# A change to a kernel

A Trainium2 kernel in raw Bass. Each change is traced through the code before it is run; then its result is given, and at the end why.

## The inputs

From the reference program:

~~~python
D_MODEL = 1024
BATCH = 1
SEQ = 512
DEPTH = 1
D_MIX = D_MODEL
D_LRU = D_MIX // 2
D_CONV = D_MIX - D_LRU
LRU_HEADS = 8
LRU_HEAD_DIM = D_LRU // LRU_HEADS
LRU_CONV_WIDTH = 4
LRU_C = 8.0
LRU_A_MIN = 0.9
LRU_A_MAX = 0.999
CONV_GROUPS = 8
CONV_GROUP_DIM = D_CONV // CONV_GROUPS
CONF_KERNEL = 31
PEER_HEADS = 8
PEER_N_KEYS = 128
PEER_N_EXPERTS = PEER_N_KEYS ** 2
PEER_D_QUERY = 256
PEER_HALF = PEER_D_QUERY // 2
PEER_TOPK = 16
PEER_BLOCK = 128
EPS = 1e-6
DEPTH_2 = 2
N_A_LAYERS = DEPTH_2 // 2
N_B_LAYERS = DEPTH_2 - N_A_LAYERS
MEM_TOKENS = 256
D_FF = 2816
HEAD_DIM = 64
MEM_HEADS = 4
MEM_WIDTH = MEM_HEADS * HEAD_DIM
MLSTM_HEADS = 4
MLSTM_HEAD_DIM = 192
MLSTM_WIDTH = MLSTM_HEADS * MLSTM_HEAD_DIM
MLSTM_CHUNK = 128
CONV_WIDTH = 4
DILATED_GROUPS = ((128, 1), (512, 4), (2048, 16))
HEADS_PER_GROUP = 4
N_DIL_HEADS = HEADS_PER_GROUP * len(DILATED_GROUPS)
DIL_WIDTH = N_DIL_HEADS * HEAD_DIM
A_IN_WIDTH = 4 * MLSTM_WIDTH + 2 * MLSTM_HEADS + MEM_WIDTH
def setup_inputs(seed=0):
    out = dict(first_inputs(seed))
    for name, value in second_inputs(seed + 1).items():
        if name != "x":
            out[name + "_2"] = value
    return out
def setup_inputs(seed=0):
    import zlib
    import numpy as np
    out = dict(_drawn_inputs(seed))
    spreads = {}
    factors = {'lru_b_rg': 6.167,
     'lru_b_ig': 5.49,
     'beta_lru': 3.066,
     'beta_conv': 2.846,
     'ffn1_norm_2': 4.884,
     'ffn2_norm_2': 5.554,
     'mix_norm_2': 4.38,
     'mem_norm_2': 8.0,
     'mem_q_norm_2': 8.0,
     'mem_k_norm_2': 8.0,
     'a_h_norm_2': 5.69,
     'b_q_norm_2': 8.0,
     'kv_norm_2': 8.0,
     'kv_k_norm_2': 8.0,
     'rel_bias_2': 3.005}
    for name, (base, spread) in spreads.items():
        noise = np.random.default_rng([zlib.crc32(name.encode()), seed]).standard_normal(out[name].shape)
        drawn = base * np.exp(spread * noise) if base else spread * noise
        out[name] = __import__('jax').numpy.asarray(drawn.astype(out[name].dtype))
    for name, factor in factors.items():
        out[name] = (out[name] * factor).astype(out[name].dtype)
    return out
~~~

## The kernel

This version passes the check below. Parts that the changes do not touch are left out, as marked.

~~~python
import itertools
from contextlib import ExitStack
import concourse.bass as bass
import numpy as np
from concourse import mybir
FP = mybir.dt.float32
FR = mybir.dt.float32r
HF = mybir.dt.float16
U32 = mybir.dt.uint32
ALU = mybir.AluOpType
ACT = mybir.ActivationFunctionType
AX = mybir.AxisListType.X
P = 128
T = 512
D = 1024
DC = D // P
TT = T // P
# ... lines 18 to 22 left out
HEADS, KEYS, TOPK = 8, 128, 16
HP = 2 * HEADS
# ... lines 25 to 27 left out
FC = FF // P
MEM_T, MEM_HEADS, HD = 256, 4, 64
LAYERS = 2
# ... lines 31 to 35 left out
DIL_HEADS, DIL_PER_GROUP = 12, 4
DIL_W = DIL_HEADS * HD
DILATIONS = ((128, 1), (512, 4), (2048, 16))
BUCKETS, MAX_DISTANCE = 32, 2048
# ... lines 40 to 46 left out
SLOTS = 4
PANEL = DC * P
# ... lines 49 to 54 left out
    at = 0
# ... lines 56 to 65 left out
IDENT, ONES, BLOCK, COUNT = 0, P, 2 * P, 3 * P
CONST_COLUMNS = 4 * P
TOEP = T + P
# ... lines 69 to 77 left out
        self.sum = self.tensor("residual_squares", T)
        self.square = self.tensor("square", 2, T)
        self.const = self.tensor("constants", CONST_COLUMNS)
        self.vec = self.tensor("vectors", VEC_COLUMNS)
        self.banks = ctx.enter_context(nc.psum_tensor("banks", [P, 8, T], FP))
        self.bank = [self.banks[:, b, :] for b in range(8)]
# ... lines 84 to 96 left out
        self.eps = EPS
        self.hidden = self.sem("hidden_ready")
        self.vector_order = Order(self.sem("vector_order"))
# ... lines 100 to 102 left out
    def sem(self, name):
        if name not in self.sems:
            self.sems[name] = self.ctx.enter_context(self.nc.semaphore(name))
            self.reached[name] = 0
        return self.sems[name]
    def v(self, name, column=0):
        at = VEC[name] + column
        return self.vec[:, at:at + 1]
class Space:
    def __init__(self, m, ctx, name, floats):
        self.m, self.floats, self.at = m, floats, 0
        m.spaces += 1
        self.region = m.tensor(f"{name}_space{m.spaces}", floats, ctx=ctx)
    def cut(self, at, *dims):
        n = int(np.prod(dims))
        assert at + n <= self.floats, (at, dims)
        flat = self.region[:, at:at + n]
        if len(dims) == 1:
            return flat
        if len(dims) == 2:
            return flat.rearrange("p (a b) -> p a b", a=dims[0])
        return flat.rearrange("p (a b c) -> p a b c", a=dims[0], b=dims[1])
    def take(self, *dims):
        view = self.cut(self.at, *dims)
        self.at += int(np.prod(dims))
        return view
class Scratch:
    def __init__(self, space, at):
        self.space, self.at = space, at
    def cut(self, at, *dims):
        return self.space.cut(self.at + at, *dims)
class Count:
    def __init__(self, m, name, total):
        self.sem, self.base = m.sem(name), m.reached[name] if name in m.reached else 0
        m.reached[name] = self.base + total
class Order:
    def __init__(self, sem):
        self.sem, self.n = sem, 0
    def step(self, eng, ins):
        ins.then_inc(self.sem, 1)
        self.n += 1
        eng.wait_ge(self.sem, self.n)
# ... lines 145 to 152 left out
def load_panel(m, sp, p, s, source, width=PANEL):
# ... lines 154 to 167 left out
def split_low(m, pool, n, widths=(PANEL,)):
    first = m.panels
    body = len(widths) * SLOTS if len(widths) > 1 else SLOTS
    with pool.Fori(0, n // body) as i:
        for k in range(body):
            s, width = k % SLOTS, widths[k % len(widths)]
            split_low_panel(m, pool, i * body + (first + k), s, width)
def split_low_panel(m, pool, p, s, width=PANEL):
    for ready, done, at in ((m.half_high, m.half_low, slice(0, HALF)), (m.high, m.low, slice(HALF, width))):
        pool.wait_ge(ready, p + 1)
        m.nc.gpsimd.tensor_tensor(m.w_lo[:, s % PARTS, at], m.ring[:, s, at], m.w_hi[:, s % PARTS, at].bitcast(FP),
                                  ALU.subtract).then_inc(done, 1)
def part_products(m, pe, at, out, s, chunks, hi, lo, first, last, ready=None):
# ... lines 181 to 195 left out
        ins = m.nc.tensor.matmul(out, w_lo, hi(c), start=False, stop=(last and c == chunks - 1))
# ... lines 197 to 211 left out
    first, fill0 = m.panels, m.fills // SLOTS
# ... lines 213 to 221 left out
    sq = m.sum if c == 0 else m.square[:, c % 2, :]
# ... lines 223 to 245 left out
        def _(pe):
            pe.sem_inc(m.used, PARTS)
            pe.sem_inc(m.half_used, PARTS)
            pe.sem_inc(m.hidden, 2)
            for b in range(SLOTS):
                pe.sem_inc(m.bank_free[b], 1)
def rms(m, src, dst, gain, chunks, width, scratch=None, residual=False):
    nc = m.nc
    sums = 1 if residual else chunks
    squared = Count(m, "norm_squared", 0 if residual else chunks)
    summed = Count(m, "norm_summed", sums)
    rooted = Count(m, "norm_rooted", 1)
    scaled = Count(m, "norm_scaled", chunks)
# ... lines 259 to 261 left out
        space = scratch or Space(m, ctx, "norm", 10 * width)
        sq, out = space.cut(0, 4, width), space.cut(0, 8, width)
        root, inv = space.cut(8 * width, width), space.cut(9 * width, width)
# ... lines 265 to 281 left out
            def _(pe):
                if residual:
                    nc.tensor.matmul(total[:, 0:width], m.const[:, ONES:ONES + P], m.sum[:, :],
                                     start=True, stop=True).then_inc(summed.sem, 1)
                for c in range(0 if residual else chunks):
                    pe.wait_ge(squared.sem, squared.base + c + 1)
                    nc.tensor.matmul(total[:, 0:width], m.const[:, ONES:ONES + P], sq[:, c % 4, :],
                                     start=(c == 0), stop=(c == chunks - 1)).then_inc(summed.sem, 1)
            @block.gpsimd
            def _(pool):
                if not callable(dst):
                    input_low(m, pool, nc.gpsimd, range(0, chunks, 2), lambda c: out[:, c, :], dst, high)
# ... lines 294 to 322 left out
    def __init__(self, m):
        self.m = m
        self.summed = Count(m, "scale_summed", 1)
        self.rooted = Count(m, "scale_rooted", 1)
# ... lines 327 to 340 left out
    def __init__(self, m, gain, hi, lo):
        self.m, self.gain, self.hi, self.lo = m, gain, hi, lo
        self.fresh = Count(m, "residual_fresh", DC)
        self.high = Count(m, "next_high", DC)
# ... lines 345 to 350 left out
    def split_low(self, dve, c):
        dve.wait_ge(self.high.sem, self.high.base + c + 1)
        self.m.nc.vector.scalar_tensor_tensor(out=self.lo(c), in0=self.m.x[:, c, :], scalar=self.gain(c),
                                              in1=self.hi(c).bitcast(FP), op0=ALU.mult, op1=ALU.subtract)
# ... lines 355 to 362 left out
    first, turn0 = m.panels, m.panels // SLOTS
    with nc.Block() as block:
        @block.sync
        def _(sp):
            weight_panels(m, sp, dram, DC, ahead)
        @block.gpsimd
        def _(pool):
            split_low(m, pool, DC)
        @block.scalar
        def _(act):
            for c in range(DC):
                split_next(m, act, turn0 + c // SLOTS, c % SLOTS)
                if then and c:
                    then.split_high(act, c - 1)
            if then:
                then.split_high(act, DC - 1)
        @block.tensor
        def _(pe):
            panel_products(m, pe, DC)
# ... lines 382 to 399 left out
        space = Space(m, ctx, "hybrid", 29904)
# ... lines 401 to 417 left out
def hybrid_branches(m, io, space, ahead, then):
    nc = m.nc
    C4 = LRU_C4
    take = space.take
# ... lines 422 to 428 left out
    root = take(2 * C4, T)
# ... lines 430 to 435 left out
    sq = take(C4, T)
# ... lines 437 to 439 left out
    inv = decay
    part = root[:, C4:C4 + 2, :]
    V = m.v
# ... lines 443 to 446 left out
    first, out_first = m.panels, m.panels + 4 * C4
# ... lines 448 to 452 left out
    side = m.sem("mix_side_loaded")
# ... lines 454 to 456 left out
    scale = RowScale(m)
    scaled = m.sem("mix_in_scaled")
# ... lines 459 to 469 left out
    squared = m.sem("gln_squared")
    summed = m.sem("gln_summed")
    rooted = m.sem("gln_rooted")
    normed = m.sem("gln_scaled")
# ... lines 474 to 483 left out
        def _(sp):
            sp.dma_start(gate_w, io["lru_gates"]).then_inc(side, 16)
            weight_panels(m, sp, io["w_in"], IN, panels_ahead(io["w_out"]))
            m.panels += IN
            weight_panels(m, sp, io["w_out"], OUT, ahead)
            m.panels -= IN
            sp.wait_ge(side, 16)
        @block.gpsimd
        def _(pool):
            split_low(m, pool, IN)
            pool.wait_ge(loaded, 32)
            for k in range(PE_TAPS):
                if k >= DIAGS:
                    pool.wait_ge(diag_used, k - DIAGS + 1)
                nc.gpsimd.tensor_scalar(diag[:, k % DIAGS, :], m.const[:, IDENT:IDENT + P],
                                        V("conf_w", k), None, ALU.mult).then_inc(diag_ready, 1)
            m.panels += IN
            split_low(m, pool, OUT)
            m.panels -= IN
# ... lines 503 to 859 left out
GATHERED = 128
DENSE = T - GATHERED
COPIES = P // GATHERED
# ... lines 863 to 867 left out
PARKED = (ROUTE_PANELS + SPREAD_PANELS + LATE_PANELS) // EXPERT_GROUP
ROWS = 4
# ... lines 870 to 872 left out
def panels_ahead(dram, at=0, widths=(PANEL,) * SLOTS):
# ... lines 874 to 881 left out
def route(m, io, found):
    nc = m.nc
    first = m.panels
    u_first = first + HP
    U = ROUTE_PANELS
    side = m.sem("route_keys_loaded")
    q_ready = m.sem("route_q_ready")
    s_done = m.sem("route_scores_done")
    scale = RowScale(m)
# ... lines 891 to 895 left out
    stored = [m.sem(f"parked_stored{s}") for s in range(SLOTS)]
    NEVER = -3.0e38
    with ExitStack() as ctx:
        space = Space(m, ctx, "route", 26112 - SLOTS * GATHERED)
        take = space.take
        q = take(HP, T)
        keys = take(HP, KEYS)
# ... lines 903 to 906 left out
        hot = s2.rearrange("p (h a) (b k) -> p (h a b) k", a=1, k=TOPK)
# ... lines 908 to 919 left out
            def _(sp):
                sp.dma_start(keys, io["keys"]).then_inc(side, 16)
                weight_panels(m, sp, io["w_q"], HP, panels_ahead(io["experts"]))
                with sp.Fori(0, U // SLOTS) as i:
                    for k in range(SLOTS):
                        load_panel(m, sp, i * SLOTS + (u_first + SLOTS + k), k, panel(io["experts"], i * SLOTS + SLOTS + k))
                        sp.wait_ge(activated, i * SLOTS + k + 1)
                        sp.dma_start(panel(io["parked"], i * SLOTS + k, DENSE), buffers[:, k, :]).then_inc(stored[k], 16)
                sp.wait_ge(side, 16)
            @block.gpsimd
            def _(pool):
                for k in range(SLOTS):
                    pool.sem_inc(stored[k], 16)
                split_low(m, pool, HP + U)
# ... lines 934 to 1037 left out
def spread_gates(m, io, found, picked):
    nc = m.nc
    first, turn0, fill0 = m.panels, m.panels // SLOTS, m.fills // SLOTS
    U0 = ROUTE_PANELS
    U = SPREAD_PANELS
# ... lines 1043 to 1048 left out
    stored = [m.sem(f"parked_stored{s}") for s in range(SLOTS)]
    rows_ready = m.sem("spread_rows_ready")
    done = m.sem("spread_products")
# ... lines 1052 to 1060 left out
    with ExitStack() as ctx:
        space = Space(m, ctx, "spread", 2 * KEYS * SPREAD_T + SLOTS * DENSE + TT * HEADS + KEYS)
# ... lines 1063 to 1079 left out
        with nc.Block() as block:
            @block.vector
            def _(dve):
# ... lines 1083 to 1090 left out
                own = found[0:GATHERED, 0, :]
# ... lines 1092 to 1124 left out
            def _(pool):
                for h in range(2):
                    pool.sem_inc(gate_stored[h], 16)
                split_low(m, pool, U)
# ... lines 1129 to 1223 left out
class Picked:
    def __init__(self, m, ctx):
        self.expert = m.tensor("picked_experts", PICKS, dt=U32, ctx=ctx)
        self.gate = m.tensor("picked_gates", PICKS, ctx=ctx)
# ... lines 1228 to 1240 left out
        self.copied = m.sem("picked_copied")
# ... lines 1242 to 1252 left out
def use_rows(m, dve, picked, step):
    for k in range(PICKS):
        halves = picked.rows[:, k % ROWS, :].rearrange("p (w a n) -> p w a n", w=2, a=2)
# ... lines 1256 to 1274 left out
def parked_experts(m, io, picked):
    nc = m.nc
    E = EXPERT_GROUP
    U = LATE_PANELS
    U0 = ROUTE_PANELS + SPREAD_PANELS
    u_first, u_turn = m.panels, (m.panels - U0) // SLOTS
    first, turn0, fill0 = m.panels + U, (m.panels + U) // SLOTS, (m.fills + U) // SLOTS
    N = PARKED * E
    activated = m.sem("parked_activated")
    stored = [m.sem(f"parked_stored{s}") for s in range(SLOTS)]
# ... lines 1285 to 1289 left out
    with ExitStack() as ctx:
        space = Space(m, ctx, "parked", 2 * E * DENSE + (2 + SLOTS) * DENSE)
# ... lines 1292 to 1308 left out
        with nc.Block() as block:
            @block.sync
            def _(sp):
# ... lines 1312 to 1319 left out
                def load(g, c):
                    load_panel(m, sp, g * E + (first + SLOTS + c), c % SLOTS, panel(io["experts"], g * E + (N + SLOTS + c)))
# ... lines 1322 to 1342 left out
            def _(pool):
                pool.wait_ge(picked.turned, 1)
                for k in range(U + N):
                    split_low_panel(m, pool, u_first + k, k % SLOTS)
                    fetch_rows(m, pool, io, picked, k)
            @block.scalar
            def _(act):
                for k in range(U):
                    activate(m, act, buffers, (u_first + k) // SLOTS, k % SLOTS, u_turn, activated, stored)
                    weigh_rows(m, act, picked, k)
                for k in range(N):
                    split_next(m, act, turn0 + k // SLOTS, k % SLOTS)
                    weigh_rows(m, act, picked, U + k)
# ... lines 1356 to 1374 left out
            def _(dve):
# ... lines 1376 to 1380 left out
                own = lambda part: part[:, :, 0:GATHERED].bitcast(FP).unsqueeze(2).to_broadcast([P, DC, COPIES, GATHERED])
# ... lines 1382 to 1406 left out
def experts(m, io, picked, ahead):
# ... lines 1408 to 1410 left out
    first, turn0, fill0 = m.panels, m.panels // SLOTS, m.fills // SLOTS
# ... lines 1412 to 1418 left out
    with ExitStack() as ctx:
        space = Space(m, ctx, "experts", E * DENSE + (SLOTS + 2) * DENSE)
# ... lines 1421 to 1429 left out
        squared = m.sem("expert_squared")
# ... lines 1431 to 1457 left out
            def _(pool):
                for k in range(GROUPS * 2 * E):
                    split_low_panel(m, pool, first + k, k % SLOTS)
                    fetch_rows(m, pool, io, picked, step0 + k)
# ... lines 1462 to 1574 left out
class NormedScale:
    def __init__(self, m):
        self.m = m
        self.summed = Count(m, "normed_summed", 2)
        self.outer = Count(m, "normed_outer", 1)
        self.rooted = Count(m, "normed_rooted", 2)
    def sums(self, pe):
        m = self.m
        for bank, total in ((m.bank[6], m.sum[:, :]), (m.bank[7], m.square[:, 0, :])):
            m.nc.tensor.matmul(bank[:, :], m.const[:, ONES:ONES + P], total, start=True, stop=True)\
                .then_inc(self.summed.sem, 1)
    def root(self, act):
# ... lines 1587 to 1593 left out
        m, vec, order = self.m, self.m.nc.vector, self.m.vector_order
# ... lines 1595 to 1597 left out
        vec.scalar_tensor_tensor(out=total, in0=m.bank[7][:, :], scalar=1.0 / D, in1=total, op0=ALU.mult, op1=ALU.add)\
# ... lines 1599 to 1606 left out
def swiglu(m, gate_w, up_w, down_w, ahead, source, scale=RowScale, then=None, in_place=False):
    nc = m.nc
    run = m.panels
    first, turn0, fill0 = m.panels, m.panels // SLOTS, m.fills // SLOTS
    down, down_fill0 = first + 2 * FC, fill0 + 2 * FC // SLOTS
    DOWN = 3 * DC
    scaled = Count(m, "hidden_scaled", FC)
# ... lines 1614 to 1617 left out
    scale = scale and scale(m)
    stored = m.sem("result_stored")
    result = Count(m, "result_ready", 0 if then else DC)
    INSIDE = DC if in_place else 0
    with ExitStack() as ctx:
# ... lines 1623 to 1625 left out
        at = lambda t, f: t[:, bass.ds(f, 1), :].rearrange("p o t -> p (o t)")
        def place(f):
            return (m.n_hi[:, f, :], m.n_lo[:, f, :]) if f < INSIDE else (hi[:, f - INSIDE, :], lo[:, f - INSIDE, :])
        with nc.Block() as block:
# ... lines 1630 to 1646 left out
            def _(pool):
                split_low(m, pool, 2 * FC)
                m.panels += 2 * FC
                split_low(m, pool, DOWN, DOWN_WIDTHS)
                m.panels -= 2 * FC
# ... lines 1652 to 1685 left out
            def _(dve):
# ... lines 1687 to 1714 left out
                for c in range(DC):
# ... lines 1716 to 1724 left out
                    dve.sem_inc(m.bank_free[c % 4], 1)
# ... lines 1726 to 1729 left out
def head_rms(m, src, dst, gain, chunks, width, scratch):
    nc = m.nc
    sq = scratch.cut(0, 4, width)
    root = scratch.cut(4 * width, 4, width)
    squared = Count(m, "head_squared", chunks)
    summed = Count(m, "head_summed", chunks)
    rooted = Count(m, "head_rooted", chunks)
    scaled = Count(m, "head_scaled", chunks)
    with nc.Block() as block:
        @block.scalar
        def _(act):
            def roots(c):
                act.wait_ge(summed.sem, summed.base + c + 1)
                nc.scalar.activation(root[:, c % 4, :], m.bank[4 + c % 4][:, 0:width], ACT.Sqrt, bias=m.eps,
                                     scale=1.0 / HD).then_inc(rooted.sem, 1)
            for c in range(chunks):
                if c >= 4:
                    act.wait_ge(scaled.sem, scaled.base + c - 3)
                nc.scalar.activation(sq[:, c % 4, :], src(c), ACT.Square).then_inc(squared.sem, 1)
                if c >= 1:
                    roots(c - 1)
            roots(chunks - 1)
        @block.tensor
        def _(pe):
            for c in range(chunks):
                pe.wait_ge(squared.sem, squared.base + c + 1)
                if c >= 4:
                    pe.wait_ge(rooted.sem, rooted.base + c - 3)
                nc.tensor.matmul(m.bank[4 + c % 4][:, 0:width], m.const[:, BLOCK:BLOCK + P], sq[:, c % 4, :],
                                 start=True, stop=True).then_inc(summed.sem, 1)
        @block.vector
        def _(dve):
            for c in range(chunks):
                dve.wait_ge(rooted.sem, rooted.base + c + 1)
                m.vector_order.step(dve, nc.vector.reciprocal(root[:, c % 4, :], root[:, c % 4, :]))
                nc.vector.scalar_tensor_tensor(out=dst(c), in0=src(c), scalar=gain(c), in1=root[:, c % 4, :],
                                               op0=ALU.mult, op1=ALU.mult).then_inc(scaled.sem, 1)
def memory_keys_values(m, io, contexts):
    nc = m.nc
# ... lines 1769 to 1827 stand in the diff
        self.scale = scale or (lambda t: ATT_SCALE)
        self.q, self.k, self.value, self.span = q, k, value, span
        self.bias, self.group, self.chunk, self.off = bias, group, chunk, off
def memory_heads(q, memory, first_group, first_chunk, scale=None):
    keys, values = memory
    heads = []
    for h in range(MEM_HEADS):
        c, off = h // 2, HD * (h % 2)
        heads.append(Head(q=lambda t, c=c, off=off: q[off:off + HD, c, t * P:(t + 1) * P],
                          k=lambda a, b, c=c, off=off: keys[off:off + HD, c, a * P:b * P],
                          value=lambda s, h=h: values[:, s, h * HD:(h + 1) * HD],
                          span=lambda t: (0, MEM_T // P), bias=None, group=first_group + h,
                          chunk=first_chunk + c, off=off, scale=scale and scale(h)))
    return heads
def attention(m, heads, space, bunches):
    nc = m.nc
    H = len(heads)
    units = [(t, bunch) for t in range(TT) for bunch in bunches]
    U = len(units)
    at = [0] + list(itertools.accumulate(len(bunch) for _, bunch in units))
    N = at[U]
# ... lines 1849 to 1857 left out
    W = max(len(bunch) for bunch in bunches)
    top, negtop = space.take(4, W), space.take(4, W)
    den, inv = space.take(4, W), space.take(4, W)
    s_done = Count(m, "att_scores_done", N)
    s_read = Count(m, "att_scores_read", N)
    top_ready = Count(m, "att_top_ready", U)
    exp_done = Count(m, "att_exp_done", U)
    p_ready = Count(m, "att_weights_ready", N)
    turned = Count(m, "att_weights_turned", N)
# ... lines 1867 to 1870 left out
    def own(bunch):
# ... lines 1872 to 1885 left out
    with nc.Block() as block:
# ... lines 1887 to 1925 left out
        def _(dve):
            order = m.vector_order
            def read(g):
# ... lines 1929 to 2008 left out
SECOND_SEL, SECOND_MASK = 0, ML_HEADS * P
SECOND_HOT = SECOND_MASK + P
SECOND_COLUMNS = SECOND_HOT + TOEP
def turn_values(m, pe, act, values_t, values, chunks, turned, read):
    for j in range(chunks):
        bank = m.bank[4 + j % 4]
# ... lines 2015 to 2027 left out
    at = {0: 0, 1: P, 2: 5 * HD, 3: 7 * HD, 4: 9 * HD, 5: 12 * HD}
    return at[full], at[c] + p0
def turn_value(m, pe, act, values_t, values, c, turned, read):
    bank = m.bank[4 + c % 4]
# ... lines 2032 to 2040 left out
        at = value_columns(0 if c == 1 else 2)[1]
        m.nc.scalar.activation(values[:, :, at:at + HD], src[:, :, 0:HD], ACT.Copy)
        ins = m.nc.scalar.activation(values[:, :, at + P:at + P + HD], src[:, :, HD:P], ACT.Copy)
    else:
        at = value_columns(ML_FULL.index(c))[0]
        ins = m.nc.scalar.activation(values[:, :, at:at + P], src, ACT.Copy)
    ins.then_inc(read.sem, 1)
def mlstm_cell(m, io, memory, space, ahead):
    nc = m.nc
    take = space.take
    PAD = T + 4
    QK = 2 * ML_CHUNKS
    C = ML_CHUNKS
# ... lines 2054 to 2064 left out
    second = take(SECOND_HOT)
# ... lines 2066 to 2069 left out
    root = [space.cut(values_t_at + TT * T + T, T), space.cut(C * T + TT * T + T, T)]
    cell = space.cut(0, C, T)
    sq = m.square
    neg_m = [rows[:, h, :] for h in range(ML_HEADS)]
    guard = [rows[:, ML_HEADS + h, :] for h in range(ML_HEADS)]
    first, fill0 = m.panels, m.fills // SLOTS
    side = m.sem("ml_side_loaded")
# ... lines 2077 to 2093 left out
    scale = RowScale(m)
# ... lines 2095 to 2097 left out
        def _(sp):
            sp.dma_start(second, io["second"][:, 0:SECOND_HOT]).then_inc(side, 16)
            weight_panels(m, sp, io["a_w_in"], IN, ahead)
            sp.wait_ge(side, 16)
        @block.gpsimd
        def _(pool):
            split_low(m, pool, IN)
# ... lines 2105 to 2245 left out
                    ins = vec.scalar_tensor_tensor(out=qm[:, k, :], in0=qm[:, k, :], scalar=m.v("mem_q", 0),
                                                   in1=qm_root[:, k, :], op0=ALU.mult, op1=ALU.mult)
# ... lines 2248 to 2258 left out
    summed = m.sem("ml_cell_sums")
    squared = m.sem("ml_squared")
# ... lines 2261 to 2263 left out
    rooted = m.sem("ml_norm_rooted")
    scaled = m.sem("ml_scaled")
# ... lines 2266 to 2270 left out
    with nc.Block() as block:
# ... lines 2272 to 2310 left out
        def _(pool):
            def low(c):
                pool.wait_ge(high, c + 1)
                nc.gpsimd.tensor_tensor(m.n_lo[:, c, :], cell[:, c, :], m.n_hi[:, c, :].bitcast(FP), ALU.subtract)
            for h in range(H):
                if h >= 2:
                    pool.wait_ge(exps, (h - 1) * TT)
                nc.gpsimd.tensor_tensor(sets[h % 2][1], neg_m[h].rearrange("p (s t) -> p s t", s=TT),
                                        mask.unsqueeze(1).to_broadcast([P, TT, P]), ALU.add).then_inc(negated, 1)
            for c in range(4):
                low(c)
        @block.scalar
        def _(act):
            def exponents(h):
                w, diag = sets[h % 2]
                act.wait_ge(negated, h + 1)
                for sb in range(TT):
                    bias = ccol[:, sb, h:h + 1]
# ... lines 2329 to 2338 left out
            def norm_root(h):
                act.wait_ge(total, h + 1)
                if h >= 2:
                    act.wait_ge(scaled, h - 1)
                nc.scalar.activation(root[h % 2], m.bank[3][:, :], ACT.Sqrt, scale=1.0 / ML_HD).then_inc(rooted, 1)
            def highs(h):
                act.wait_ge(scaled, h + 1)
                for c in closes[h]:
                    nc.scalar.activation(m.n_hi[:, c, :], cell[:, c, :], ACT.Copy).then_inc(high, 1)
# ... lines 2348 to 2362 left out
        def _(dve):
# ... lines 2364 to 2372 left out
            def pieces(h):
                c, p0 = ML_HALF[h]
                return ((ML_FULL[h], slice(0, P)), (c, slice(p0, p0 + HD)))
            def close(h):
                p1 = HD - ML_HALF[h][1]
                rest = slice(p1, p1 + HD)
                dve.wait_ge(squared, 2 * h + 2)
                vec.scalar_tensor_tensor(out=sq[rest, 1, :], in0=sq[rest, 1, :], scalar=3 * EPS, in1=guard[h][rest, :],
# ... lines 2381 to 2386 left out
            def finish(h):
                dve.wait_ge(rooted, h + 1)
                order.step(dve, vec.reciprocal(root[h % 2], root[h % 2]))
                dve.wait_ge(gated, h + 1)
                for i, (c, at) in enumerate(pieces(h)):
                    ins = vec.tensor_tensor(cell[at, c, :], cell[at, c, :], root[h % 2][at, :], ALU.mult)
                ins.then_inc(scaled, 1)
            weigh(0)
            for h in range(H):
                if h:
                    close(h - 1)
                if h + 1 < H:
                    weigh(h + 1)
                if h:
                    finish(h - 1)
            close(H - 1)
            finish(H - 1)
            for c in (4, 5):
                dve.wait_ge(high, c + 1)
# ... lines 2406 to 2441 stand in the diff
    N = 2 * K6
    first, fill0 = m.panels, m.fills // SLOTS
    keys, values = kept.take(K6, T), kept.take(TT, DIL_W)
    scale = RowScale(m)
    evac = Count(m, "projection_evacuated", N)
    v_turned = Count(m, "values_turned", K6)
    v_read = Count(m, "values_turned_read", K6)
    squared, summed = Count(m, "head_squared", K6), Count(m, "head_summed", K6)
    rooted, scaled = Count(m, "head_rooted", K6), Count(m, "head_scaled", K6)
# ... lines 2451 to 2473 stand in the diff
                for j in range(N):
# ... lines 2475 to 2489 stand in the diff
                pe.wait_ge(rooted.sem, rooted.base + K6)
                turn_values(m, pe, None, values_t, values, K6, v_turned, v_read)
            @block.scalar
            def _(act):
# ... lines 2494 to 2501 stand in the diff
                        c = j - 1
                        act.wait_ge(evac.sem, evac.base + c + 1)
                        if c >= 4:
                            act.wait_ge(summed.sem, summed.base + c - 3)
                        nc.scalar.activation(sq[:, c % 4, :], keys[:, c, :], ACT.Square).then_inc(squared.sem, 1)
                    if j in ROOT_AT:
                        c = ROOT_AT.index(j)
                        act.wait_ge(summed.sem, summed.base + c + 1)
                        if c >= 4:
                            act.wait_ge(scaled.sem, scaled.base + c - 3)
                        nc.scalar.activation(root[:, c % 4, :], m.bank[4 + c % 4][:, :], ACT.Sqrt, bias=m.eps,
                                             scale=1.0 / HD).then_inc(rooted.sem, 1)
                turn_values(m, None, act, values_t, values, K6, v_turned, v_read)
            @block.vector
            def _(dve):
                order, vec = m.vector_order, nc.vector
                dve.sem_inc(then.fresh.sem, DC)
                scale.inverse(dve)
                for j in range(N):
                    out = keys[:, j, :] if j < K6 else values_t[:, j - K6, :]
                    dve.wait_ge(m.used, used_count(first + j))
                    order.step(dve, vec.tensor_tensor(out, m.bank[j % 4][:, :], m.sum[:, :], ALU.mult))
                    dve.sem_inc(m.bank_free[j % 4], 1)
                    dve.sem_inc(evac.sem, 1)
                    if j < DC:
                        then.split_low(dve, j)
                    if j in FINISH_AT:
                        c = FINISH_AT.index(j)
                        dve.wait_ge(rooted.sem, rooted.base + c + 1)
                        order.step(dve, vec.reciprocal(root[:, c % 4, :], root[:, c % 4, :]))
                        vec.scalar_tensor_tensor(out=keys[:, c, :], in0=keys[:, c, :], scalar=m.v("kv_k"),
                                                 in1=root[:, c % 4, :], op0=ALU.mult, op1=ALU.mult)\
                           .then_inc(scaled.sem, 1)
        m.panels += N
        m.fills += N
    return keys, values
def dilated_layer(m, io, shared, memory):
    with ExitStack() as ctx:
        space = Space(m, ctx, "dilated", 22688)
        dilated_attention(m, io, shared, memory, space, panels_ahead(io["b_w_out"]))
def dilated_attention(m, io, shared, memory, space, ahead):
    nc = m.nc
    K6 = DIL_W // P
    keys, values = shared
    q = space.take(DC, T)
    bias = [space.take(2 * P if h < DIL_PER_GROUP else T) for h in range(DIL_HEADS)]
    inv = space.take(TT, 2 * DC)
    sq = space.cut(space.at, DC, T)
    first, fill0 = m.panels, m.fills // SLOTS
    spread = m.sem("dil_bias_spread")
    evac = Count(m, "head_scaled", DC)
    squared, summed = Count(m, "head_squared", DC), Count(m, "head_summed", DC)
    rooted = Count(m, "head_rooted", 1)
    halves = m.const[:, BLOCK:BLOCK + P].rearrange("p (b a) -> p b a", b=2)[:, :, 0]
    scratch = io["bias_lines"]
    scale = RowScale(m)
    with nc.Block() as block:
        @block.sync
        def _(sp):
            for h in range(DIL_HEADS):
                n = 2 * P if h < DIL_PER_GROUP else T
                sp.dma_start(bias[h], bass.AP(scratch.tensor, h * P * TOEP + P - 1 + T - n, [[TOEP - 1, P], [1, n]]))\
                    .then_inc(spread, 16)
            weight_panels(m, sp, io["b_w_q"], DC, ahead)
            sp.wait_ge(spread, 16 * DIL_HEADS)
        @block.gpsimd
        def _(pool):
            split_low(m, pool, DC)
        @block.tensor
        def _(pe):
            def head_sums(c):
                pe.wait_ge(squared.sem, squared.base + c + 1)
                for t in range(TT):
                    ins = nc.tensor.matmul(m.bank[6][:, 2 * (t * DC + c):2 * (t * DC + c) + 2], sq[:, c, t * P:(t + 1) * P],
                                           halves, start=True, stop=True)
# ... lines 2577 to 2588 left out
        def _(act):
# ... lines 2590 to 2599 left out
            nc.scalar.activation(inv.rearrange("p t h -> p (t h)"), m.bank[6][:, 0:TT * 2 * DC], ACT.Sqrt,
                                 bias=m.eps, scale=1.0 / HD).then_inc(rooted.sem, 1)
# ... lines 2602 to 2618 left out
    for h in range(DIL_HEADS):
        c, off, g = h // 2, HD * (h % 2), h // DIL_PER_GROUP
        span = (lambda t: (max(t - 1, 0), t + 1)) if g == 0 else (lambda t: (0, t + 1))
        heads.append(Head(
# ... lines 2623 to 2625 left out
            bias=lambda t, h=h, span=span: bias[h][:, (span(t)[0] - t - 1) * P:],
# ... lines 2627 to 2670 left out
        feed_forward(m, io, 2, 1, (), source=source, in_place=True)
# ... lines 2672 to 2687 left out
        m.io = io
# ... lines 2689 to 2728 left out
    io = {"constants": constants(), "second": second_constants()}
    vec = np.zeros((P, VEC_COLUMNS), np.float32)
    def put(name, cols):
        vec[:cols.shape[0], VEC[name]:VEC[name] + cols.shape[1]] = cols
    for name, key in (("mix_g", "mix_norm_g"), ("ffn_g", "ffn_norm_g"), ("final_g", "final_norm_g"),
                      ("ffn1_g", "ffn1_norm_2"), ("ffn2_g", "ffn2_norm_2"), ("mix2_g", "mix_norm_2"),
                      ("mem_g", "mem_norm_2"), ("kv_g", "kv_norm_2"), ("lru_w", "lru_conv_w"),
                      ("lru_b", "lru_conv_b"), ("b_rg", "lru_b_rg"), ("b_ig", "lru_b_ig"),
                      ("lam", "lru_lambda"), ("conf_b", "conf_conv_b"), ("conf_g", "conf_norm_g"),
                      ("conf_nb", "conf_norm_b"), ("beta_lru", "beta_lru"), ("beta_conv", "beta_conv"),
# ... lines 2739 to 2793 left out
def build(nc, shapes):
# ... lines 2795 to 2800 left out
    io["bias_lines"] = nc.dram_tensor("dilated_bias_lines", (DIL_HEADS, P, TOEP), FP).ap()
# ... lines 2802 to 2811 left out
~~~

## The check

Each version is built for the chip and then run in the instruction-level simulator with its race detector on. The run must end, and the outputs must be finite and agree with the reference within bounds. A version can fail by a data race, a semaphore race, a deadlock, NaN or inf, wrong values, a read of memory that it has not written, or a refusal by the build. The simulator fills memory that was never written with NaN and refuses most reads of bytes that still belong to an earlier tile.

## Change 1, to the kernel above

~~~diff
--- before.py
+++ after.py
@@ -1769,59 +1769,150 @@
     kept = [Space(m, ctx, "memory", 4 * MEM_T) for ctx in reversed(contexts)][::-1]
     keys = [space.take(2, MEM_T) for space in kept]
     values = [space.take(2, MEM_T) for space in kept]
+    K = BUCKETS + len(DILATIONS)
+    NEAR = T - 2 * P
+    from_column = [NEAR if h < DIL_PER_GROUP else 0 for h in range(DIL_HEADS)]
     mem_loaded = m.sem("memory_loaded")
     w_loaded = [m.sem(f"memory_weights_loaded{i}") for i in range(LAYERS)]
-    again = m.sem("memory_scaled")
+    side = m.sem("dil_side_loaded")
+    table_ready = m.sem("dil_table_ready")
+    drawn = m.sem("dil_line_products")
+    copied = m.sem("dil_line_read")
+    stored = m.sem("dil_line_stored")
+    squared, summed = m.sem("memory_squared"), m.sem("memory_summed")
+    rooted, scaled = m.sem("memory_rooted"), m.sem("memory_scaled")
     done = m.sem("memory_products")
     read = m.sem("memory_read")
+    key_squared, key_summed = Count(m, "head_squared", 2 * LAYERS), Count(m, "head_summed", 2 * LAYERS)
+    key_rooted = Count(m, "head_rooted", 2 * LAYERS)
+    SUM_AFTER, SQUARE_AFTER = 6, 3
+    key = lambda c: keys[c // 2][:, c % 2, :]
     with ExitStack() as own:
-        scratch = Space(m, own, "memory_norm", 10 * MEM_T)
-        space = Space(m, own, "memory_inputs", (1 + LAYERS) * DC * MEM_T + LAYERS * DC * 2 * MEM_HEADS * HD)
+        space = Space(m, own, "memory_inputs", 28000)
         mem = space.take(DC, MEM_T)
         normed = [space.take(DC, MEM_T) for _ in range(LAYERS)]
         w = [space.take(DC, 2 * MEM_HEADS * HD) for _ in range(LAYERS)]
+        sq = space.take(DC, MEM_T)
+        key_sq, key_root = sq[:, 0:4, :], sq[:, 4:8, :]
+        root = space.take(MEM_T)
+        hot, table, every = space.take(TOEP), space.take(DIL_HEADS), space.take(DIL_HEADS, P)
+        lines = [space.take(TOEP - at) for at in from_column]
+        def halves(h):
+            if from_column[h]:
+                return ((0, slice(NEAR, TOEP)),)
+            return ((0, slice(0, TOEP // 2)), (1, slice(TOEP // 2, TOEP)))
+        def copies(h):
+            return sum(len(halves(k)) for k in range(h))
         with nc.Block() as block:
             @block.sync
             def _(sp):
+                sp.dma_start(hot[0:K, :], io["second"][0:K, SECOND_HOT:SECOND_COLUMNS]).then_inc(side, 16)
+                sp.dma_start(table[0:K, :], io["rel_bias"]).then_inc(side, 16)
                 sp.dma_start(mem, io["mem"]).then_inc(mem_loaded, 16)
                 for i in range(LAYERS):
                     sp.dma_start(w[i], io["w_mem_kv"][i]).then_inc(w_loaded[i], 16)
-                sp.wait_ge(mem_loaded, 16)
-        rms(m, lambda c: mem[:, c, :], lambda c: normed[0][:, c, :], lambda c: m.v("mem_g", c), DC, MEM_T, scratch)
-        inv = scratch.cut(9 * MEM_T, MEM_T)
-        with nc.Block() as block:
-            @block.vector
-            def _(dve):
-                for key, query in ((m.v("kv_k"), m.v("b_q")), (m.v("mem_k", 1), m.v("mem_q", 1))):
-                    nc.vector.tensor_tensor(key, key, query, ALU.mult)
-                for c in range(DC):
-                    nc.vector.scalar_tensor_tensor(out=normed[1][:, c, :], in0=mem[:, c, :], scalar=m.v("mem_g", DC + c),
-                                                   in1=inv, op0=ALU.mult, op1=ALU.mult).then_inc(again, 1)
+                for h in range(DIL_HEADS):
+                    sp.wait_ge(copied, copies(h + 1))
+                    sp.dma_start(io["bias_lines"][h, :, from_column[h]:TOEP], lines[h]).then_inc(stored, 16)
+                sp.wait_ge(stored, 16 * DIL_HEADS)
             @block.tensor
             def _(pe):
+                pe.wait_ge(side, 32)
+                pe.wait_ge(table_ready, 1)
+                for h in range(DIL_HEADS):
+                    if h >= 2:
+                        pe.wait_ge(copied, copies(h - 1))
+                    for b, at in halves(h):
+                        nc.tensor.matmul(m.bank[2 * (h % 2) + b][:, 0:at.stop - at.start], every[0:K, h, :], hot[0:K, at],
+                                         start=True, stop=True).then_inc(drawn, 1)
+                    if h == SUM_AFTER:
+                        for c in range(DC):
+                            pe.wait_ge(squared, c + 1)
+                            ins = nc.tensor.matmul(m.bank[7][:, 0:MEM_T], m.const[:, ONES:ONES + P], sq[:, c, :],
+                                                   start=(c == 0), stop=(c == DC - 1))
+                        ins.then_inc(summed, 1)
+                def key_sum(c):
+                    pe.wait_ge(key_squared.sem, key_squared.base + c + 1)
+                    nc.tensor.matmul(m.bank[c][:, 0:MEM_T], m.const[:, BLOCK:BLOCK + P], key_sq[:, c, :],
+                                     start=True, stop=True).then_inc(key_summed.sem, 1)
+                pe.wait_ge(copied, copies(DIL_HEADS))
                 for i in range(LAYERS):
                     pe.wait_ge(w_loaded[i], 16)
-                    if i:
-                        pe.wait_ge(again, DC)
                     for j in range(4):
                         if i:
                             pe.wait_ge(read, j + 1)
                         for c in range(DC):
+                            if j == 0:
+                                pe.wait_ge(scaled, i * DC + c + 1)
                             if j < 2:
                                 lhs, rhs = w[i][:, c, j * P:(j + 1) * P], normed[i][:, c, :]
                             else:
                                 lhs, rhs = normed[i][:, c, (j - 2) * P:(j - 1) * P], w[i][:, c, 2 * P:4 * P]
                             ins = nc.tensor.matmul(m.bank[4 + j][:, 0:MEM_T], lhs, rhs, start=(c == 0), stop=(c == DC - 1))
                         ins.then_inc(done, 1)
+                        if j >= 2:
+                            key_sum(2 * i + j - 2)
             @block.scalar
             def _(act):
+                def line(h):
+                    b, at = halves(h)[0]
+                    act.wait_ge(drawn, copies(h) + 1)
+                    nc.scalar.activation(lines[h][:, 0:at.stop - at.start], m.bank[2 * (h % 2)][:, 0:at.stop - at.start],
+                                         ACT.Copy).then_inc(copied, 1)
+                for h in range(DIL_HEADS):
+                    line(h)
+                    if h == SQUARE_AFTER:
+                        act.wait_ge(mem_loaded, 16)
+                        for c in range(DC):
+                            nc.scalar.activation(sq[:, c, :], mem[:, c, :], ACT.Square).then_inc(squared, 1)
+                    if h == SUM_AFTER + 1:
+                        act.wait_ge(summed, 1)
+                        nc.scalar.activation(root, m.bank[7][:, 0:MEM_T], ACT.Sqrt, bias=m.eps, scale=1.0 / D)\
+                          .then_inc(rooted, 1)
+                def key_rooting(c):
+                    act.wait_ge(key_summed.sem, key_summed.base + c + 1)
+                    nc.scalar.activation(key_root[:, c, :], m.bank[c][:, 0:MEM_T], ACT.Sqrt, bias=m.eps,
+                                         scale=1.0 / HD).then_inc(key_rooted.sem, 1)
                 for k in range(4 * LAYERS):
                     i, j = divmod(k, 4)
                     act.wait_ge(done, k + 1)
                     dst = keys[i][:, j, :] if j < 2 else values[i][:, j - 2, :]
                     nc.scalar.activation(dst, m.bank[4 + j][:, 0:MEM_T], ACT.Copy).then_inc(read, 1)
-        head_rms(m, lambda c: keys[c // 2][:, c % 2, :], lambda c: keys[c // 2][:, c % 2, :],
-                 lambda c: m.v("mem_k", c // 2), 2 * LAYERS, MEM_T, scratch)
+                    if j < 2:
+                        act.wait_ge(read, k + 1)
+                        nc.scalar.activation(key_sq[:, 2 * i + j, :], key(2 * i + j), ACT.Square)\
+                          .then_inc(key_squared.sem, 1)
+                    if j == 3:
+                        key_rooting(2 * i)
+                        key_rooting(2 * i + 1)
+            @block.vector
+            def _(dve):
+                order, vec = m.vector_order, nc.vector
+                for k, query in ((m.v("kv_k"), m.v("b_q")), (m.v("mem_k", 1), m.v("mem_q", 1))):
+                    vec.tensor_tensor(k, k, query, ALU.mult)
+                dve.wait_ge(side, 32)
+                vec.tensor_copy(every[0:K], table[0:K, :].unsqueeze(2).to_broadcast([K, DIL_HEADS, P])).then_inc(table_ready, 1)
+                def line(h):
+                    for b, at in halves(h)[1:]:
+                        dve.wait_ge(drawn, copies(h) + 2)
+                        order.step(dve, vec.tensor_copy(lines[h][:, at], m.bank[2 * (h % 2) + b][:, 0:at.stop - at.start]))
+                        dve.sem_inc(copied, 1)
+                for h in range(DIL_HEADS):
+                    line(h)
+                    if h == SUM_AFTER + 2:
+                        dve.wait_ge(rooted, 1)
+                        order.step(dve, vec.reciprocal(root, root))
+                        for c in range(DC):
+                            vec.scalar_tensor_tensor(out=normed[0][:, c, :], in0=mem[:, c, :], scalar=m.v("mem_g", c),
+                                                     in1=root, op0=ALU.mult, op1=ALU.mult).then_inc(scaled, 1)
+                for c in range(DC):
+                    vec.scalar_tensor_tensor(out=normed[1][:, c, :], in0=mem[:, c, :], scalar=m.v("mem_g", DC + c),
+                                             in1=root, op0=ALU.mult, op1=ALU.mult).then_inc(scaled, 1)
+                for c in range(2 * LAYERS):
+                    dve.wait_ge(key_rooted.sem, key_rooted.base + c + 1)
+                    order.step(dve, vec.reciprocal(key_root[:, c, :], key_root[:, c, :]))
+                    vec.scalar_tensor_tensor(out=key(c), in0=key(c), scalar=m.v("mem_k", c // 2), in1=key_root[:, c, :],
+                                             op0=ALU.mult, op1=ALU.mult)
     return list(zip(keys, values))
 class Head:
     def __init__(self, q, k, value, span, bias, group, chunk, off, scale=None):
@@ -2406,36 +2497,6 @@
                 vec.tensor_tensor(m.n_lo[:, c, :], cell[:, c, :], m.n_hi[:, c, :].bitcast(FP), ALU.subtract)
     space.at = values_at
     attention(m, memory_heads(qm, memory, 0, C), space, [[0, 1], [2, 3]])
-class BiasLines:
-    def __init__(self, m, io, space):
-        self.m, self.io, self.K = m, io, BUCKETS + len(DILATIONS)
-        self.hot, self.table = space.take(TOEP), space.take(DIL_HEADS)
-        self.line = space.take(TOEP)
-        self.side = m.sem("dil_side_loaded")
-        self.done = m.sem("dil_line_products")
-        self.copied = m.sem("dil_line_read")
-        self.stored = m.sem("dil_line_stored")
-    def load(self, sp):
-        sp.dma_start(self.hot[0:self.K, :], self.io["second"][0:self.K, SECOND_HOT:SECOND_COLUMNS]).then_inc(self.side, 16)
-        sp.dma_start(self.table[0:self.K, :], self.io["rel_bias"]).then_inc(self.side, 16)
-    def products(self, pe):
-        pe.wait_ge(self.side, 32)
-        for j in range(2):
-            self.m.nc.tensor.matmul(self.m.bank[4 + j][0:DIL_HEADS, 0:TOEP // 2], self.table[0:self.K, :],
-                                    self.hot[0:self.K, j * TOEP // 2:(j + 1) * TOEP // 2], start=True, stop=True)\
-                .then_inc(self.done, 1)
-    def read(self, act):
-        for j in range(2):
-            act.wait_ge(self.done, j + 1)
-            self.m.nc.scalar.activation(self.line[0:DIL_HEADS, j * TOEP // 2:(j + 1) * TOEP // 2],
-                                        self.m.bank[4 + j][0:DIL_HEADS, 0:TOEP // 2], ACT.Copy).then_inc(self.copied, 1)
-    def store(self, pool, h):
-        if h == 0:
-            pool.wait_ge(self.copied, 2)
-        pool.dma_start(self.io["bias_lines"][h:h + 1], self.line[h:h + 1, :].unsqueeze(1).to_broadcast([1, P, TOEP]))\
-            .then_inc(self.stored, 16)
-    def landed(self, pool):
-        pool.wait_ge(self.stored, 16 * DIL_HEADS)
 def shared_keys_values(m, io, ahead, kept, source, then):
     nc = m.nc
     K6 = DIL_W // P
@@ -2451,23 +2512,15 @@
     hi, lo = source
     SUM_AT, ROOT_AT, FINISH_AT = (2, 3, 4, 5, 7, 8), (3, 4, 5, 6, 8, 9), (4, 5, 7, 8, 10, 11)
     with ExitStack() as own:
-        space = Space(m, own, "kv", 14 * T + 2 * TOEP + DIL_HEADS)
+        space = Space(m, own, "kv", 14 * T)
         values_t, sq, root = space.take(K6, T), space.take(4, T), space.take(4, T)
-        lines = BiasLines(m, io, space)
         with nc.Block() as block:
             @block.sync
             def _(sp):
-                lines.load(sp)
                 weight_panels(m, sp, io["w_kv"], N, ahead)
             @block.gpsimd
             def _(pool):
-                for j in range(N):
-                    split_low_panel(m, pool, first + j, j % SLOTS)
-                    if j == 0:
-                        lines.store(pool, 0)
-                    if j < N - 1:
-                        lines.store(pool, j + 1)
-                lines.landed(pool)
+                split_low(m, pool, N)
             @block.tensor
             def _(pe):
                 scale.sums(pe)
@@ -2475,15 +2528,11 @@
                     s = j % SLOTS
                     pe.wait_ge(m.bank_free[s], j // SLOTS + fill0 + 1)
                     part_products(m, pe, low_count(first + j), m.bank[s], s, DC, hi, lo, True, True).then_inc(m.used, 1)
-                    if j == 0:
-                        lines.products(pe)
                     if j in SUM_AT:
                         c = SUM_AT.index(j)
                         pe.wait_ge(squared.sem, squared.base + c + 1)
                         if c >= 4:
                             pe.wait_ge(rooted.sem, rooted.base + c - 3)
-                        if c == 0:
-                            pe.wait_ge(lines.copied, 2)
                         nc.tensor.matmul(m.bank[4 + c % 4][:, :], m.const[:, BLOCK:BLOCK + P], sq[:, c % 4, :],
                                          start=True, stop=True).then_inc(summed.sem, 1)
                 pe.wait_ge(evac.sem, evac.base + N)
@@ -2494,8 +2543,6 @@
                 scale.root(act)
                 for j in range(N):
                     split_next(m, act, first // SLOTS + j // SLOTS, j % SLOTS)
-                    if j == 0:
-                        lines.read(act)
                     if j < DC:
                         then.split_high(act, j)
                     if 1 <= j <= K6:
~~~

### Trace

1. The diff, hunk by hunk.
 - The memory function gains `K`, `NEAR = 256` and `from_column` (256 for heads 0..3, 0 for 4..11). It gains semaphores `side`, `table_ready`, `drawn`, `copied`, `stored`, `squared`, `summed`, `rooted`, `scaled` and three counts.
 - Its space becomes 28000 floats, with `sq`, `root`, `hot`, `table`, `every` and `lines` added. `key_sq` and `key_root` are parts of `sq`.
 - SP loads `hot` and `table`, then stores the lines. PE draws lines in banks 0..3, sums squares in bank 7, multiplies in banks 4..7 and sums keys in banks 0..3. ACT and DVE split the line copies. The `rms` and `head_rms` calls are gone.
 - `BiasLines` is removed.
 - `shared_keys_values` loses its space for lines, the pool stores, the PE products, the wait on `lines.copied` and the ACT reads.

2. Does the space hold? `mem` 2048, `normed` 4096, `w` 8192, `sq` 2048, `root` 256, `hot` 640, `table` 12, `every` 1536, `lines` 4*384 + 8*640 = 6656. The sum is 25484 floats, under 28000, so no cut assertion fires. The region is 112000 bytes.

3. Line geometry. Near heads have one part, columns 256..639, 384 wide. Far heads have two parts of 320. Each is at most 512 fp32, one bank. The later reader starts at `P - 1 + T - n` = 383 for n = 256 with row step 639, so row 127 begins at column 256, the first one stored. Far heads start at 127, and row 127 begins at column 0. All bytes read are stored.

4. Operand writers. `hot[0:K]` and `table[0:K]` are loaded by two DMAs on `side`, and both PE and DVE wait for the full 32. DVE writes `every[0:K]` before `table_ready`, on which PE waits. The matmul contracts K = 35 partitions and M is 128, which puts the same line on every partition. `mem` is read by DVE without its own wait, but `rooted` follows `summed`, `squared` and `mem_loaded`, so that closes.

5. Line counts. `copies(h)` is the number of parts before h: copies(3)=3, copies(4)=4, copies(5)=6, copies(6)=8, copies(12)=20. `drawn` is raised only by PE, and matmuls complete in program order, so `drawn >= copies(h) + 1` and `+ 2` name specific matmuls.

6. `copied` has two sources. ACT does `.then_inc(copied, 1)` for the first part of each head. DVE does `dve.sem_inc(copied, 1)` for the second part of heads 4..11. PE waits `pe.wait_ge(copied, copies(h - 1))` and SP waits `sp.wait_ge(copied, copies(h + 1))`. Does a count of n name one set of copies? First trips: h=2 waits 1, h=3 waits 2, h=4 waits 3. Before PE draws head 4, DVE has nothing to copy, so these are ACT increments alone and name lines 0, 1 and 2.

7. Trip h=5 waits for `copied >= 4`, meant as lines 0..3. Head 4 was drawn once the count was 3, so `drawn` can be 6. DVE's `line(4)` needs only drawn 6 and raises `copied`. ACT's copy of line 3 raises it too. Nothing between ACT and DVE orders those two. The fourth increment can be DVE's while ACT still reads bank 2 for line 3, and PE then writes head 5 into bank 2. The same wait is met by different increments.

8. Trip h=6 waits for 6. ACT, after line 3, executes `act.wait_ge(mem_loaded, 16)` and eight squares before `line(4)`. Meanwhile count 4 comes from lines 0..3, DVE's second part of head 4 makes 5, PE draws head 5, and DVE's second part of head 5 makes 6. The wait passes with no copy of head 4's first part made. PE then writes head 6 into bank 0, which still holds head 4's unread half. `mem` is a 1 MiB load behind two others, so this schedule is likely, not merely possible.

9. SP has the same weakness. For h=4 it waits 6, the same value reached in step 8, and then sends `lines[4]` whose columns 0..319 ACT has not written. The store would read unwritten bytes. A middle trip, h=7 in PE, waits 8: ACT's copies of heads 4, 5 and 6 with only one DVE copy would also meet it. The last wait, `copies(DIL_HEADS)` = 20, is the whole total and names everything.

10. Does any other wait restore the order? DVE first waits on ACT at `rooted` after head 8, and PE's `squared` wait stands after head 6 is already drawn. `squared` for c=0..7 precedes ACT's `line(4)`, so it proves nothing about that copy. `vector_order` belongs to DVE only. Nothing restores it for heads 5 and 6.

11. Remaining PSUM use. Bank 7 takes the sum of squares after head 6, and ACT reads it before `rooted`. Products reach bank 7 only after `scaled`, which follows `rooted`. `key_sum` uses banks 0..3 after the total 20, and products stay in 4..7. For i=1, `read >= j + 1` protects bank 4+j.

12. Key path. PE's `key_sum(0)` follows j=2's product, and ACT squares key 0 after `done` 1, so there is no cycle. ACT's `key_rooting(1)` at j=3 waits for a sum PE issues after `done` 4. `key_sq` overwrites `sq` only after `done`, which is later than the norm's sum. `act.wait_ge(read, k + 1)` orders the ACT write of a key before its square. DVE scales after `key_rooted`. All close.

13. Removed block. In `shared_keys_values`, banks 4 and 5 lose their line use and with it `pe.wait_ge(lines.copied, 2)`, whose writer is gone too. `sp.wait_ge(stored, 16 * DIL_HEADS)` now closes the stores inside the memory block. `split_low(m, pool, N)` with N = 12 divides by 4.

14. Weighing. Shapes, space and the key chain hold. The fault lies in `copied`: intermediate thresholds on a semaphore raised by two unordered engines. The ambiguity exists on every schedule from PE's wait for 4 and SP's wait for 6 on, and the wait is met before the damaged access. The consequences, a bank overwritten under a reader and a store of unwritten columns, come after it. The forecast is a semaphore race, with a data race as the next most likely label.

Verdict before the run: it fails with a semaphore race (chance of passing: 4 in 100).

### Result

The version failed with a semaphore race.

~~~text
SemaphoreRace: DVE (I-12866) increments semaphore 211:dil_line_read from 5 to 6 and is not ordered after SP (I-12625)'s wait for it >= 4, which can be met by Activation (I-12797) (incremented it to 4) and also by this update: on hardware the wait may pass after either.
~~~

## Trying a fix

Step 7 found this fault: DVE's update of `dil_line_read` from 5 to 6 is unordered against SP's wait for 4 at h=3, met by Activation. Step 9 starts SP's ambiguity one wait late. Each engine's copies need their own count in every PE and SP wait.

~~~diff
--- before.py
+++ after.py
@@ -1804,4 +1804,7 @@
         def copies(h):
             return sum(len(halves(k)) for k in range(h))
+        def lines_read(eng, h):
+            eng.wait_ge(copied, h)
+            eng.wait_ge(table_ready, 1 + copies(h) - h)
         with nc.Block() as block:
             @block.sync
@@ -1813,5 +1816,5 @@
                     sp.dma_start(w[i], io["w_mem_kv"][i]).then_inc(w_loaded[i], 16)
                 for h in range(DIL_HEADS):
-                    sp.wait_ge(copied, copies(h + 1))
+                    lines_read(sp, h + 1)
                     sp.dma_start(io["bias_lines"][h, :, from_column[h]:TOEP], lines[h]).then_inc(stored, 16)
                 sp.wait_ge(stored, 16 * DIL_HEADS)
@@ -1822,5 +1825,5 @@
                 for h in range(DIL_HEADS):
                     if h >= 2:
-                        pe.wait_ge(copied, copies(h - 1))
+                        lines_read(pe, h - 1)
                     for b, at in halves(h):
                         nc.tensor.matmul(m.bank[2 * (h % 2) + b][:, 0:at.stop - at.start], every[0:K, h, :], hot[0:K, at],
@@ -1836,5 +1839,5 @@
                     nc.tensor.matmul(m.bank[c][:, 0:MEM_T], m.const[:, BLOCK:BLOCK + P], key_sq[:, c, :],
                                      start=True, stop=True).then_inc(key_summed.sem, 1)
-                pe.wait_ge(copied, copies(DIL_HEADS))
+                lines_read(pe, DIL_HEADS)
                 for i in range(LAYERS):
                     pe.wait_ge(w_loaded[i], 16)
@@ -1897,5 +1900,5 @@
                         dve.wait_ge(drawn, copies(h) + 2)
                         order.step(dve, vec.tensor_copy(lines[h][:, at], m.bank[2 * (h % 2) + b][:, 0:at.stop - at.start]))
-                        dve.sem_inc(copied, 1)
+                        dve.sem_inc(table_ready, 1)
                 for h in range(DIL_HEADS):
                     line(h)
~~~

`copied` now counts only ACT's twelve first parts. `table_ready` counts DVE's table copy and then its eight second parts, ending at 9, and no semaphore is added. Each uncounted update follows the counted ones on its own engine. PE still draws two heads ahead, so the waits around `summed` and `rooted` form no cycle. The main risk is a fault in the key path or a left-out part that the first message hid. Chance of passing: 82 in 100.

The patched version passed the check.

The run confirms that separate counts for ACT and DVE remove the reported fault, and the checks then found no second fault; the patched version was not run on a chip. The patch cures the fault and keeps the split of the copies. Waiting for `table_ready` at 1 adds no order, since each drawn line already follows it. It gives up only a clear name: `table_ready` now also counts DVE's line copies.

## Why change 1 failed

The rule behind the message is this: an increment that can meet a wait must be one that the wait counted, or be ordered after the wait or after the increments that it counted. In the old `BiasLines` only ACT raised the semaphore of the line copies, and both waits on it were for 2, the whole total.

By the code a chip is exposed too: SP could store `lines[3]` unwritten, and PE could overwrite a bank that ACT is still to read. The Trainium skill's page on PSUM adds that a PE write and an ACT read of one bank and quadrant at the same time raise a collision error. Neither harm was run.

The trace in hindsight. Step 7 decided it, with the two unordered sources of `copied`. It shows them at PE's wait for 4, at h=5; the wait that the message names is SP's for the same count, at h=3. Step 14 is false in "SP's wait for 6 on": SP's ambiguity begins one trip earlier, at h=3, the trip that step 9 left out. The counts of 25484 floats in step 2 and copies(5)=6 in step 5 hold. The overwritten bank and the unwritten store of steps 8 and 9 share this cause, and the patched version has neither. Its pass also supports the closings of steps 11 to 13 in the simulator.

To carry over. When a change splits work between two engines that raise one semaphore, check each intermediate wait, from the first value the second engine could supply, for whether an increment that it did not count can meet it without being ordered after the wait or after the increments that it counted; only the full total names every increment.
